# A change to a kernel

A Trainium2 kernel in raw Bass. Each change is traced through the code before it is run; then its result is given, and at the end why.

## The inputs

From the reference program:

~~~python
D_MODEL = 1024
BATCH = 1
SEQ = 128
DEPTH = 1
DEC_BATCH = 1
DEC_SEQ = 512
PAST_LEN = 128
GRID_W = 64
H_ATT = 8
HEAD_DIM = 64
D_ATT = H_ATT * HEAD_DIM
D_HYENA = 512
D_MIX = D_ATT + D_HYENA
D_IN = 3 * D_ATT + 3 * D_HYENA
NA_ROWS = 8
NA_COLS = 16
Q_BLOCK = 128
SHORT_CONV = 3
FILTER_BANDS = 16
EMB_DIM = 1 + 2 * FILTER_BANDS
FILTER_FF = 64
DECAY_TARGET = 1e-2
FAST_DECAY_PCT = 0.3
SLOW_DECAY_PCT = 1.5
MIN_DECAY = math.log(DECAY_TARGET) / SLOW_DECAY_PCT
MAX_DECAY = math.log(DECAY_TARGET) / FAST_DECAY_PCT
N_GROUPS = 4
EXPERTS_PER_GROUP = 4
N_EXPERTS = N_GROUPS * EXPERTS_PER_GROUP
TOP_K = 2
D_EXPERT = 512
N_MOD = 6
EPS = 1e-6
NEG_INF = -1e30
kernel_name = "hybrid_na_hyena_hmoe_diffusion_step"
f32 = jnp.float32
~~~

The reference program's inputs, by name, type and shape:

~~~text
x_prompt: float32 [1, 128, 1024]
x_sample: float32 [1, 512, 1024]
cache_k: float32 [1, 1, 128, 8, 64]
cache_v: float32 [1, 1, 128, 8, 64]
c: float32 [1, 1024]
c_ctx: float32 [1024]
w_ada: float32 [1, 1024, 6144]
b_ada: float32 [1, 6144]
norm1_g: float32 [1, 1024]
w_in: float32 [1, 1024, 3072]
rpb: float32 [1, 8, 15, 31]
conv_w: float32 [1, 3, 1536]
conv_b: float32 [1, 1536]
filt_w1: float32 [1, 33, 64]
filt_b1: float32 [1, 64]
filt_w2: float32 [1, 64, 64]
filt_b2: float32 [1, 64]
filt_w3: float32 [1, 64, 1024]
filt_freq: float32 [1, 64]
hyena_skip: float32 [1, 512]
gnorm_att: float32 [1, 512]
gnorm_hyena: float32 [1, 512]
w_out: float32 [1, 1024, 1024]
norm2_g: float32 [1, 1024]
router_grp_w: float32 [1, 1024, 4]
router_grp_b: float32 [1, 4]
router_exp_w: float32 [1, 1024, 16]
router_exp_b: float32 [1, 16]
w_gate: float32 [1, 16, 1024, 512]
w_up: float32 [1, 16, 1024, 512]
w_down: float32 [1, 16, 512, 1024]
final_g: float32 [1024]
~~~

## The kernel

This version passes the check below. Parts that the changes do not touch are left out, as marked.

~~~python
import math
from contextlib import ExitStack
import numpy as np
import concourse.bass as bass
from concourse import mybir
F32 = mybir.dt.float32
F16 = mybir.dt.float16
F32R = mybir.dt.float32r
I32 = mybir.dt.int32
U32 = mybir.dt.uint32
ALU = mybir.AluOpType
ACT = mybir.ActivationFunctionType
AX = mybir.AxisListType.X
P = 128
D = 1024
KT = D // P
LAT, CTX = 512, 128
TOK = LAT + CTX
NT = TOK // P
CT = NT - 1
H, DH = 8, 64
CH = 512
CB = CH // P
GRID_W, NA_ROWS, NA_COLS = 64, 8, 16
ROWS = LAT // GRID_W
FF, EMB = 64, 33
NG, EPG = 4, 4
NE = NG * EPG
FE = 512
# ... lines 30 to 35 left out
PI_C = float(np.float32(TWO_PI - PI_A - PI_B))
CAP = 128
QW = 1024
# ... lines 39 to 46 stand in the diff
    jobs = []
    turn = [0]
    def add(name, eng, bank=None):
        if bank is None:
            bank = turn[0] % 6
            turn[0] += 1
        jobs.append((name, bank, eng))
    for layer in range(2):
        for i in range(2):
# ... lines 56 to 67 stand in the diff
            add(("kf", kt, ri), "act")
    for k in range(KT):
# ... lines 70 to 76 left out
    for t in range(NT):
        add(("zT", t), "act")
# ... lines 79 to 86 stand in the diff
    for c in "qk":
        for cb in range(CB):
            add((c, cb), "act")
# ... lines 90 to 95 stand in the diff
    units = [(b, h) for b in range(NT) for h in range(H)]
    for u in range(-2, len(units) + 1):
# ... lines 98 to 106 left out
    turn[0] = 0
# ... lines 108 to 119 left out
JOBS = psum_jobs()
JOB = {name: i for i, (name, _, _) in enumerate(JOBS)}
# ... lines 122 to 130 stand in the diff
PROJ = [(w, next(i for i, c in enumerate(CHUNKS) if c == ("win", w))) for w in HY + [WQ, WK, WV]]
WIN_KB = [[167, 171, 140, 178], [182, 186, 190, 194], [167, 171, 140, 178],
          [147, 151, 155, 159], [163, 167, 188, 192], [171, 178, 182, 163]]
HYROW = range(3)
def last_jobs():
    seen, out = 0, []
    for c in CHUNKS:
        if c[0] == "dft":
# ... lines 139 to 145 stand in the diff
            out.append(("wh", NT - 1, c[1]))
        elif c[1] in HY:
# ... lines 148 to 151 left out
LAST_JOB = last_jobs()
# ... lines 153 to 155 left out
def program(nc, a, outs):
    ctx = ExitStack()
    with ctx:
        def sb(name, shape, dt=F32):
            return ctx.enter_context(nc.sbuf_tensor(name, shape, dt))
        def sem(name):
            return ctx.enter_context(nc.semaphore(name))
        bank = [ctx.enter_context(nc.psum_tensor(f"bank{i}", [P, 512], F32)) for i in range(8)]
        KB = 256
        def part(name, kb, shape, dt=F32R):
# ... lines 166 to 177 left out
        slot = [part(f"slot{i}", kb, [P, 4 * QW], F32)[:, :] for i, kb in enumerate(slot_kb)]
        WL = [part(f"WL{i}", kb, [P, 4, QW]) for i, kb in enumerate(slot_kb)]
        big = sb("big", [P, 198 * KB])
        def at(kb, *shape):
            n = int(np.prod(shape))
            v = big[:, int(kb * KB):int(kb * KB) + n]
            if len(shape) == 1:
                return v
            names = "abcd"[:len(shape)]
            return v.rearrange(f"p ({' '.join(names)}) -> p {' '.join(names)}",
                               **{x: s for x, s in zip(names[1:], shape[1:])})
        x = at(64, NT, D)
# ... lines 190 to 200 stand in the diff
        z = at(114.25, CB, UW)
        x0 = at(124.5, CB, UW)
# ... lines 203 to 212 left out
        base = at(145, H, NA_ROWS, 3 * NA_COLS)
# ... lines 214 to 231 left out
        gt2 = at(116, 2, D)
        fg = at(124, D)
# ... lines 234 to 256 stand in the diff
        tri = sb("tri", [P, P])
        iota = sb("iota", [P, P], F16)
        tid = sb("tid", [P, NT], F16)
        rw = sb("rw", [P, KT, NG + NE])
        rb = sb("rb", [P, NG + NE])
        ss = sb("ss", [P, 8, NT])
        rmx = sb("rmx", [P, 4])
# ... lines 264 to 272 stand in the diff
        over = sb("over", [1, 1], I32)
        rsh = sb("rsh", [P, 2, NT])
        sel = at(160, 2, NT, P // 2).bitcast(F16)
        idx = sb("idx", [P, 2], I32)
        m_dram = nc.dram_tensor("m_scratch", [2, 6 * D], F32).ap()
# ... lines 278 to 282 left out
        drained = {"act": sem("act_bank_drained"), "dve": sem("dve_bank_drained")}
        chunk_in = [sem(f"chunk_in{i}") for i in range(NRING)]
# ... lines 285 to 292 stand in the diff
        cond_ok = sem("cond_ok")
        sin_arg, sin_ok = sem("sin_arg"), sem("sin_ok")
        filt_ok = sem("filt_ok")
# ... lines 296 to 307 left out
        n_rt, h2_ok = sem("n_rt"), sem("h2_ok")
        h2_out = [sem("h2_out0"), sem("h2_out1")]
# ... lines 310 to 316 stand in the diff
        gather_go = sem("gather_go")
        sel_ok, idx_full, idx_ok = sem("sel_ok"), sem("idx_full"), sem("idx_ok")
# ... lines 319 to 328 left out
        g2row_in, pn_ok = sem("g2row_in"), sem("probs_normed")
# ... lines 330 to 334 left out
        def full(eng, *name):
            eng.wait_ge(pe_full, JOB[name] + 1)
            return bank[JOBS[JOB[name]][1]]
        def have(eng, *name):
            eng.wait_ge(drained[JOBS[JOB[name]][2]], ORD[name])
        def drain(ins, *name):
            return ins.then_inc(drained[JOBS[JOB[name]][2]], 1)
# ... lines 342 to 370 left out
        def turned_h2(act, b):
            for g in range(2):
# ... lines 373 to 375 left out
                drain(act.copy(h2T[:, b % 2, 4 * g:4 * g + 4, :].rearrange("p a b -> p (a b)"), bk[:, :]), "h2T", b, g)
        def chunk_src(c):
            if c[0] == "dft":
# ... lines 379 to 388 stand in the diff
        def _(sp):
# ... lines 390 to 412 stand in the diff
            wg, wu, wd = a["w_gate"], a["w_up"], a["w_down"]
            def load_expert(e, s, ended=None):
                for j, w in enumerate((wg, wu, wd)):
                    if ended is not None:
                        sp.wait_ge(used[j], ended * 4)
                    src = w[bass.ds(e, 1), :, :] if not isinstance(e, int) else w[e:e + 1, :, :]
                    n = 512 if j < 2 else 1024
                    src = src.rearrange("a (k p) n -> p (a k) n", p=P)
# ... lines 421 to 424 left out
            sp.wait_ge(h2_ok, NT)
# ... lines 426 to 429 left out
            sp.wait_ge(route_ok, 1)
# ... lines 431 to 436 left out
            for t in range(NT):
                sp.wait_ge(f_ok, t + 1)
                sp.dma_start(outs["y"][t * P:(t + 1) * P, :], x[:, t, :]).then_inc(f_out, 16)
            sp.wait_ge(f_out, 16 * NT)
            sp.wait_ge(kv_out, 32)
        @block.gpsimd
        def _(pool):
            n_chain = [0]
            def link(ins):
# ... lines 446 to 451 stand in the diff
            link(pool.memset(ones[:, :], 1.0))
            link(pool.affine_select(out=tri[:, :], in_=ones[:, :], compare_op=ALU.is_gt, fill=0.0,
# ... lines 454 to 459 left out
            pool.dma_start(maskb[:, :, :], a["maskb"]).then_inc(in_small, 16)
# ... lines 461 to 466 left out
            link(pool.memset(Tm, 0.0))
            pool.wait_ge(in_small, 5 * 16)
# ... lines 469 to 475 stand in the diff
                    for dst, v, s_in in ((gt1[:, c, :], 2, gt1_in), (G2[:, c, :], 4, g2_in), (SH2[c], 3, sh2_in)):
                        pool.dma_start(dst, m_dram[c:c + 1, v * D:(v + 1) * D].rearrange("a n -> (a n)")
                                       .partition_broadcast(P)).then_inc(s_in, 16)
            for u in range(CT * H):
# ... lines 480 to 484 left out
                for j, t in enumerate(kts):
# ... lines 486 to 490 left out
                    last = pool.tensor_tensor(out, in0, in1, ALU.add)
                last.then_inc(tm_ok, 1)
# ... lines 493 to 550 left out
            for t in range(NT):
                pool.wait_ge(f_b, t + 1)
                pool.tensor_tensor(yb[:, t, :], yb[:, t, :], gt2[:, t // CT, :], ALU.mult).then_inc(f_c, 1)
        @block.scalar
        def _(act):
            n_chain = [0]
            def link(ins):
                n_chain[0] += 1
                ins.then_inc(act_chain, 1)
                act.wait_ge(act_chain, n_chain[0])
            act.dma_start(cond[:, :, :], a["cond"]).then_inc(in_cond, 16)
            act.dma_start(craw, a["ck"]).then_inc(in_ctx, 16)
            act.dma_start(g1c[:, :], a["g1c"]).then_inc(in_cond, 16)
# ... lines 564 to 583 stand in the diff
                                    accum_out=ss[:, 0, t:t + 1]))
            act.wait_ge(consts_ok, 2)
            act.activation(ss[:, 1, :], ss[:, 0, :], ACT.Sqrt, bias=epsb[:, :]).then_inc(x_rt, 1)
            for kt in range(NT):
                for ri, K in enumerate((KR, KI)):
                    b = full(act, "kf", kt, ri)
                    drain(act.copy(K[:, kt, :], b[:, :]), "kf", kt, ri)
# ... lines 591 to 596 left out
            for k in range(KT):
                have(act, "xT", k)
                act.copy(hTh[:, k, 0:LAT], hT[:, k, 0:LAT]).then_inc(hTh_ok, 1)
# ... lines 600 to 602 left out
            act.copy(hTh[:, :, LAT:TOK], hT[:, :, LAT:TOK]).then_inc(hTh_ok, 1)
            for c in range(3):
                for cb in range(CB):
# ... lines 606 to 610 left out
                    dst = ustrip[:, cb, 1:1 + LAT].rearrange("p (r b c) -> p b r c", r=ROWS, c=NA_COLS)
                    drain(act.copy(dst, b[:, :].rearrange("p (b r c) -> p b r c", r=ROWS, c=NA_COLS)), "hy", c, cb)
# ... lines 613 to 617 left out
                drain(act.copy(ustrip[:, :, LAT + 2:LAT + 2 + CTX],
                               b[:, :].rearrange("p (a n) -> p a n", n=CTX)), "hyp", c)
                have(act, "hyp", c)
                for cb in range(CB):
                    dst = (z[:, cb], ctmp[:, cb % 2], x0[:, cb])[c][:, 0:UW - 3]
# ... lines 623 to 626 left out
            for t in range(NT):
# ... lines 628 to 645 stand in the diff
            for cb in range(CB):
# ... lines 647 to 652 left out
            for cb in range(CB):
                act.activation(hyoT[:, cb, :], hyoT[:, cb, :], ACT.Copy, scale=chn[:, 1, cb:cb + 1]).then_inc(hg_ok, 1)
            have(act, "invp")
            act.dma_start(cv, a["cv"]).then_inc(in_ctx, 16)
            for ch, dst, scale in (("q", QT, DH ** -0.5), ("k", KTt, 1.0)):
                for cb in range(CB):
                    b = full(act, ch, cb)
                    drain(act.activation(dst[:, cb, 0:LAT], b[:, :], ACT.Copy, scale=scale), ch, cb)
# ... lines 661 to 664 left out
                if ch == "k":
# ... lines 666 to 671 stand in the diff
            b = full(act, "nk")
            drain(act.copy(nkb, b[:, :]), "nk")
            have(act, "nk")
            act.dma_start(outs["v"], V[:, CT, :]).then_inc(kv_out, 16)
            act.dma_start(outs["k"], nkb).then_inc(kv_out, 16)
            def exps(u):
# ... lines 678 to 682 left out
                act.activation(pr[:, u % 2, 0:n], sc[:, u % 2, 0:n], ACT.Exp, bias=nmx[:, u % 4:u % 4 + 1],
                               accum_out=rsum[:, u % 4:u % 4 + 1]).then_inc(p_ok, 1)
            def probs_turned(u):
# ... lines 686 to 689 left out
                drain(act.copy(PT[:, u % 2, 0:nk, :].rearrange("p a b -> p (a b)"), b[:, 0:nk * P]), "pt", u)
# ... lines 691 to 782 left out
        def _(dve):
            n_chain = [0]
            def link(ins):
                n_chain[0] += 1
# ... lines 787 to 844 stand in the diff
            for r in range(3):
                win_low(dve, 0, r)
            def input_low(k):
                dve.wait_ge(hTh_ok, k + 1)
                part = (slice(None), k, slice(0, LAT)) if k < KT else (slice(None), slice(None), slice(LAT, TOK))
                dve.tensor_tensor(hTl[part], hT[part], hTh[part].bitcast(F32), ALU.subtract).then_inc(hTl_ok, 1)
            for k in range(KT):
                b = full(dve, "xT", k)
                drain(dve.tensor_scalar(hT[:, k, 0:LAT], b[:, :], mcol[:, 0, k, 0:1], mcol[:, 1, k, 0:1],
# ... lines 854 to 856 left out
            for g in range(2):
# ... lines 858 to 862 left out
                drain(ins, "xTp", g)
# ... lines 864 to 866 left out
            for lo, hi in ((0, 1), (LAT + 1, LAT + 2), (UW - 2, UW)):
                dve.memset(ustrip[:, :, lo:hi], 0.0).then_inc(strip_ok, 1)
            n = 0
            for c in range(3):
# ... lines 871 to 873 left out
                for cb in range(CB):
                    n += 1
                    dst = (z[:, cb], ctmp[:, cb % 2], x0[:, cb])[c][:, 0:UW - 3]
# ... lines 877 to 883 left out
                    if c == 1:
                        dve.tensor_tensor(z[:, cb, 0:UW - 3], z[:, cb, 0:UW - 3], dst, ALU.mult).then_inc(z_ok, 1)
            for kt in range(NT):
# ... lines 887 to 891 left out
                drain(dve.tensor_tensor(yi, re[:, :], KI[:, kt, :], ALU.mult), "uf", kt, 0)
                im = full(dve, "uf", kt, 1)
                link(dve.tensor_tensor(ytmp[:, 0, :], im[:, :], KI[:, kt, :], ALU.mult))
                drain(dve.tensor_tensor(ytmp[:, 1, :], im[:, :], KR[:, kt, :], ALU.mult), "uf", kt, 1)
                have(dve, "uf", kt, 1)
# ... lines 897 to 908 stand in the diff
                drain(dve.scalar_tensor_tensor(out=t1[:, cb % 2, 0:LAT], in0=z[:, cb, 0:LAT], scalar=chn[:, 0, cb:cb + 1],
# ... lines 910 to 916 left out
            for cb in range(CB):
                ins = dve.scalar_tensor_tensor(out=t1[:, cb % 2, cb // 2 * P:cb // 2 * P + P], in0=z[:, cb, LAT + 1:LAT + 1 + CTX],
                                               scalar=chn[:, 0, cb:cb + 1], in1=b[:, cb * P:(cb + 1) * P],
                                               op0=ALU.mult, op1=ALU.add)
            drain(ins, "invp")
            have(dve, "invp")
            for cb in range(CB):
                dve.tensor_tensor(hyoT[:, cb, LAT:TOK], t1[:, cb % 2, cb // 2 * P:cb // 2 * P + P],
                                  x0[:, cb, LAT + 1:LAT + 1 + CTX], ALU.mult).then_inc(hyo_ok, 1)
# ... lines 926 to 930 left out
            b = full(dve, "hst")
# ... lines 932 to 937 stand in the diff
                b = full(dve, "s", u)
# ... lines 939 to 943 left out
                else:
                    dve.wait_ge(tm_ok, CT * H)
                drain(dve.tensor_tensor_reduce(sc[:, u % 2, 0:n], b[:, 0:n], Tm[:, u % 3, 0:n], 1.0, -3.0e38,
# ... lines 947 to 950 left out
            def normed(u):
# ... lines 952 to 955 left out
                dve.tensor_scalar(pr[:, u % 2, 0:n], pr[:, u % 2, 0:n], rinv[:, c], None, ALU.mult).then_inc(pn_ok, 1)
# ... lines 957 to 1074 left out
            def rows_low(n):
                for g in range(2):
                    dve.wait_ge(xh_ok, n * 2 + (g + 1))
                    part = slice(4 * g, 4 * g + 4)
# ... lines 1079 to 1170 left out
        def _(pe):
            def open_bank(*name):
                j = JOB[name]
                prev = [q for q in range(j) if JOBS[q][1] == JOBS[j][1]]
                if prev:
                    have(pe, *JOBS[prev[-1]][0])
                return bank[JOBS[j][1]]
            def close(ins):
                ins.then_inc(pe_full, 1)
            def group(out, terms, start=True):
                for i, (l, r) in enumerate(terms):
                    ins = pe.matmul(out, l, r, start=(i == 0), stop=(i == len(terms) - 1))
                return ins
            def chunk(c, again=0):
                i = FIRST_USE[c][again]
                pe.wait_ge(chunk_in[i % NRING], 16 * (i // NRING + 1))
                return slot[i % NRING]
# ... lines 1188 to 1218 stand in the diff
                    for cb in range(CB):
# ... lines 1220 to 1238 stand in the diff
                for ri, src in enumerate((s_flt, d_flt)):
                    b = open_bank("kf", kt, ri)
# ... lines 1241 to 1268 left out
            def win_parts(c, k, lo, hi):
                cols = slice(k % 2 * 512 + lo, k % 2 * 512 + hi)
# ... lines 1271 to 1273 left out
            def project(job, jobp, c):
# ... lines 1275 to 1279 left out
                pe.wait_ge(hTl_ok, KT + 1)
                for cb in range(CB):
                    ins = split_group(b[:, cb * P:(cb + 1) * P],
                                      [(win_parts(c, k, cb * P, (cb + 1) * P), input_parts(k, LAT, TOK))
                                       for k in range(KT)])
# ... lines 1285 to 1290 stand in the diff
                lo = t * P if t < CT else LAT + 1
                for cb in range(CB):
# ... lines 1293 to 1296 left out
            for kt in range(NT):
                for ri in range(2):
                    b = open_bank("uf", kt, ri)
                    if kt < CT:
# ... lines 1301 to 1308 stand in the diff
                b = open_bank("inv", cb)
                close(group(b[:, :], [(Y[:, kt, cb * P:(cb + 1) * P], F[:, ri, kt, :])
                                      for ri, Y in enumerate((YR, YI)) for kt in range(CT)]))
            b = open_bank("invp")
            for cb in range(CB):
                ins = group(b[:, cb * P:(cb + 1) * P], [(Y[:, CT, cb * P:(cb + 1) * P], dftp[:, 2 + ri, :])
# ... lines 1315 to 1326 stand in the diff
                                            for k in range(KT)], 5 if t == 0 else None))
            have(pe, "kp")
# ... lines 1329 to 1352 left out
            def values(u):
                b, h = u // H, u % H
                cols = slice(h * DH, (h + 1) * DH)
# ... lines 1356 to 1426 left out
            def step(p, i, s, m=None):
# ... lines 1428 to 1430 left out
                for w, freed in ((0, sil_ok), (1, hid_ok)):
# ... lines 1432 to 1434 left out
                    for r in range(4):
                        pe.wait_ge(low_ok[w], n * 4 + (r + 1))
                        for k in range(2):
                            cols = slice(k * FE, (k + 1) * FE)
# ... lines 1439 to 1450 left out
                if m != 0:
# ... lines 1452 to 1454 left out
                    for f in range(FE // P):
                        pe.wait_ge(low_ok[2], (n - 1) * 4 + (f + 1))
                        for half in range(2):
                            cols = slice(half * 512, (half + 1) * 512)
# ... lines 1459 to 1480 left out
def constants():
    f = np.float32
    feats, decs = [], []
    lo, hi = math.log(1e-2) / 1.5, math.log(1e-2) / 0.3
    deltas = np.abs(np.linspace(lo, hi, CH))
    fb = np.linspace(1e-4, 15, 16)[:, None]
    for L in (LAT, CTX):
        t = np.linspace(0.0, 1.0, L)[None, :]
# ... lines 1489 to 1496 stand in the diff
        th = 2 * np.pi * ((2 * k + 1) * n % (4 * L)) / (4 * L)
        return np.cos(th), -np.sin(th)
# ... lines 1499 to 1501 left out
    dft = np.stack([np.stack([tiles(c), tiles(s)], 1).reshape(P, -1),
                    np.stack([tiles(c.T / LAT), tiles(s.T / LAT)], 1).reshape(P, -1)])
    c, s = transforms(CTX)
    dftp = np.stack([c, s, c.T / CTX, s.T / CTX], 1)
    maskb = np.full((P, 3, 3 * NA_COLS), -1e30)
    for kind, b in enumerate((0, 1, LAT // P - 1)):
        for p in range(P):
            qc = b * NA_COLS + p % NA_COLS
            cs = min(max(qc - NA_COLS // 2, 0), GRID_W - NA_COLS)
            kc = (b - 1) * NA_COLS + np.arange(3 * NA_COLS)
# ... lines 1512 to 1518 stand in the diff
def kernel(**inp):
    import concourse.bacc as bacc
    from concourse.bass_utils import run_bass_kernel_spmd
# ... lines 1522 to 1527 stand in the diff
    shifted = np.stack([padded[:, :, NA_COLS - 1 - c:4 * NA_COLS - 1 - c] for c in range(NA_COLS)], 0)
    arrays = {
# ... lines 1530 to 1542 stand in the diff
        **constants(),
    }
# ... lines 1545 to 1558 left out
~~~

## The check

Each version is built for the chip and then run in the instruction-level simulator with its race detector on. The run must end, and the outputs must be finite and agree with the reference within bounds. A version can fail by a data race, a semaphore race, a deadlock, NaN or inf, wrong values, a read of memory that it has not written, or a refusal by the build. The simulator fills memory that was never written with NaN and refuses most reads of bytes that still belong to an earlier tile.

## Change 1, to the kernel above

~~~diff
--- before.py
+++ after.py
@@ -39,8 +39,9 @@
 HALVES = 2
 WQ, WK, WV, WX0, WX1, WVH = range(6)
 HY = [WVH, WX1, WX0]
-NA_FIRST = 4
-N_ADA = 12
+ADA_GROUPS, ADA_PARTS = 3, 4
+AW = 2048
+QUAD = 32
 def key_tiles(b):
     return [t for t in (b - 1, b, b + 1) if 0 <= t < CT] if b < CT else []
 def psum_jobs():
@@ -56,12 +57,10 @@
             add((f"mlp{layer + 1}", i), "dve")
         if layer == 0:
             add(("ckT",), "act")
-        add(("ada", layer), "dve")
     for t in range(NT):
         for d in range(2):
             add(("filt", t, d), "dve")
-    for j in range(2, NA_FIRST):
-        add(("ada", j), "dve")
+    add(("ada", 0), "dve", 7)
     add(("mcol",), "dve", 6)
     for kt in range(NT):
         for ri in range(2):
@@ -79,8 +78,7 @@
     for kt in range(NT):
         for ri in range(2):
             add(("uf", kt, ri), "dve")
-    for j in range(NA_FIRST, N_ADA):
-        add(("ada", j), "dve")
+    add(("ada", 1), "dve", 7)
     for cb in range(CB):
         add(("inv", cb), "dve")
     add(("invp",), "dve")
@@ -90,6 +88,8 @@
         add((c + "p",), "act")
         if c == "q":
             add(("hst",), "dve")
+        else:
+            add(("ada", 2), "dve", 7)
     for t in range(NT):
         add(("V", t), "act")
     add(("nk",), "act")
@@ -122,9 +122,9 @@
 ORD = {}
 for _name, _bank, _eng in JOBS:
     ORD[_name] = 1 + sum(1 for n in ORD if JOBS[JOB[n]][2] == _eng)
-CHUNKS = ([("ada", j) for j in range(NA_FIRST)] + [("dft",)] + [("win", c) for c in HY] + [("dft",)]
-          + [("ada", j) for j in range(NA_FIRST, N_ADA)] + [("idft",)]
-          + [("win", c) for c in (WQ, WK, WV)] + [("wout", n) for n in range(2)])
+CHUNKS = ([("ada", 0, 0), ("ada", 0, 1), ("dft",), ("ada", 0, 2), ("ada", 0, 3)] + [("win", c) for c in HY]
+          + [("ada", 1, 0), ("ada", 1, 1), ("dft",), ("ada", 1, 2), ("ada", 1, 3), ("ada", 2, 0), ("idft",), ("win", WQ),
+             ("ada", 2, 1), ("ada", 2, 2), ("win", WK), ("ada", 2, 3), ("win", WV)] + [("wout", n) for n in range(2)])
 NRING = 4
 NCH = len(CHUNKS)
 ESLOTS = 6
@@ -139,7 +139,7 @@
             out.append(("kf", CT - 1, 1) if seen == 0 else ("uf", CT - 1, 1))
             seen += 1
         elif c[0] == "ada":
-            out.append(c)
+            out.append(("ada", c[1]) if c[2] == ADA_PARTS - 1 else None)
         elif c[0] == "idft":
             out.append(("inv", CB - 1))
         elif c[0] == "wout":
@@ -190,11 +190,10 @@
         s_flt, d_flt = at(104, NT, CH), at(114, NT, CH)
         dec = at(124, NT, CH)
         zf = at(134, TOK)
-        mw3 = at(136.5, 2 * CH)
+        mw3 = at(136.5, 2, CH)
         mh = [at(140.5, TOK), at(143, TOK)]
         KR, KI = at(147, NT, CH), at(157, NT, CH)
         mtmp = [at(167, TOK), at(169.5, TOK)]
-        fbuf = at(172, 2, CH)
         xn = at(178, NT, D)
         UW = 644
         ustrip = at(104, CB, UW)
@@ -234,23 +233,21 @@
         ya, yb = at(0, NT, D), at(20, NT, D)
         sqd = at(147, D)
         ident = sb("ident", [P, P])
-        b_buf = [at(147, 2, 512)[0:2], at(104, 2, 512)[0:2]]
-        mrow = [at(151, 2, 512)[0:2], at(108, 2, 512)[0:2]]
-        g2row = at(112, 512)[0:2]
+        b_buf = [at(147, 512), at(135, 512), at(135, 512)]
+        mrow = [at(149, 512), at(137, 512), at(137, 512)]
+        g2row = at(145, 512)
         ckT = sb("ckT", [P, CB, P])
         craw = at(176, CH)
         cv = at(196, CH)
         cond = sb("cond", [P, KT, 2])
-        scond = sb("scond", [P, KT, 2])
-        csig = sb("csig", [P, KT, 2])
+        scond = sb("scond", [P, KT, QUAD])
         mcol = sb("mcol", [P, 2, KT, 2])
         g1c = sb("g1c", [P, KT])
         cwb = sb("cwb", [P, 3, CB, 4])
         chn = sb("chn", [P, 3, CB])
-        mlp_c = sb("mlp_c", [FF, 3])
-        mlp_f = sb("mlp_f", [FF, 2])
-        w12 = sb("w12", [FF, 2, FF])
-        bmask = sb("bmask", [P, NT])
+        mraw = sb("mraw", [P, KT, 2])
+        mlp_c = sb("mlp_c", [P, 3])
+        w12 = sb("w12", [FF, 3, FF])
         maskb = sb("maskb", [P, 3, 3 * NA_COLS])
         dftp = sb("dftp", [P, 4, P])
         ones = sb("ones", [P, P])
@@ -264,9 +261,9 @@
         nmx = sb("nmx", [P, 4])
         rsum = sb("rsum", [P, 4])
         rinv = sb("rinv", [P, 4])
-        lg = sb("lg", [P, NT, NG + NE])
+        lg = at(157, NT, NG + NE)
         R = at(151, 16, NT, NE)
-        rankm = sb("rankm", [P, NT, NE])
+        rankm = at(162.5, NT, NE)
         posf = sb("posf", [P, 2, NT])
         posi = sb("posi", [P, 2, NT], I32)
         wts = sb("wts", [P, 2, NT])
@@ -285,8 +282,10 @@
         in_mlp, in_dec, in_cond, in_small, in_x, in_base, in_ctx = (
             sem(n) for n in ("in_mlp", "in_dec", "in_cond", "in_small", "in_x", "in_base", "in_ctx"))
         in_dft = sem("in_dft")
-        b_in = [sem("b_ada_in0"), sem("b_ada_in1")]
-        m_out = [sem("m_row_out0"), sem("m_row_out1")]
+        b_in = [sem(f"b_ada_in{i}") for i in range(ADA_GROUPS)]
+        m_out = [sem("m_row_out1"), sem("m_row_out2")]
+        ada_used, scond_ok = sem("ada_chunk_used"), sem("scond_cleared")
+        w3n_ok = sem("w3_negated")
         gt1_in, g2_in, sh2_in, tail_in = sem("gt1_in"), sem("g2_in"), sem("sh2_in"), sem("tail_in")
         act_chain, dve_chain, pool_chain = sem("act_chain"), sem("dve_chain"), sem("pool_chain")
         consts_ok = sem("consts_ok")
@@ -310,7 +309,6 @@
         route_e, route_a, route_ok = sem("route_exp_arg"), sem("route_exp_ok"), sem("route_ok")
         ew_in = [sem(f"expert_w_in{i}") for i in range(ESLOTS)]
         epsb = sb("epsb", [P, 1])
-        mrow_used = sem("mod_row_turned")
         att_ok = sem("att_ok")
         assigned, shifted = sem("assigned"), sem("ranks_shifted")
         g2_done = sem("gain2_done")
@@ -379,10 +377,12 @@
                 return a["dft"][0]
             if c[0] == "idft":
                 return a["dft"][1]
-            w = {"ada": a["w_ada"], "win": a["w_in"], "wout": a["w_out"]}[c[0]]
+            if c[0] == "ada":
+                return a["w_ada"][c[2] * 2 * P:(c[2] + 1) * 2 * P, c[1] * AW:(c[1] + 1) * AW].rearrange("(k p) n -> p k n", p=P)
+            w = {"win": a["w_in"], "wout": a["w_out"]}[c[0]]
             return w[:, c[1] * 512:(c[1] + 1) * 512].rearrange("(k p) n -> p k n", p=P)
         def chunk_view(i):
-            return slot[i % NRING].rearrange("p (k n) -> p k n", n=512)
+            return slot[i % NRING].rearrange("p (k n) -> p k n", n=AW if CHUNKS[i][0] == "ada" else 512)
         pairs = NE // 2
         block = ctx.enter_context(nc.Block())
         @block.sync
@@ -390,23 +390,30 @@
             sp.dma_start(zf[0:EMB, :], a["zf"]).then_inc(in_mlp, 16)
             sp.dma_start(w12[0:EMB, 0, :], a["w1"]).then_inc(in_mlp, 16)
             sp.dma_start(w12[:, 1, :], a["w2"]).then_inc(in_mlp, 16)
+            sp.dma_start(w12[:, 2, :], a["w2"]).then_inc(in_mlp, 16)
             sp.dma_start(mlp_c[:, :], a["mlp_c"]).then_inc(in_mlp, 16)
-            sp.dma_start(mw3[0:FF, :], a["w3"]).then_inc(in_mlp, 16)
+            sp.dma_start(mw3[0:FF, 0, :], a["w3"][:, 0:CH]).then_inc(in_mlp, 16)
+            sp.dma_start(mw3[0:FF, 1, :], a["w3"][:, 0:CH]).then_inc(in_mlp, 16)
+            sp.dma_start(mw3[FF:P, 0, :], a["w3"][:, CH:2 * CH]).then_inc(in_mlp, 16)
             def load_chunk(i):
                 if i >= NRING:
-                    full(sp, *LAST_JOB[i - NRING])
+                    c = CHUNKS[i - NRING]
+                    if c[0] == "ada" and c[2] < ADA_PARTS - 1:
+                        sp.wait_ge(ada_used, c[1] * (ADA_PARTS - 1) + c[2] + 1)
+                    else:
+                        full(sp, *LAST_JOB[i - NRING])
                 src = chunk_src(CHUNKS[i])
                 if len(src.shape) == 2:
                     src = src.rearrange("p (k n) -> p k n", n=512)
                 sp.dma_start(chunk_view(i), src).then_inc(chunk_in[i % NRING], 16)
             load_chunk(0)
             sp.dma_start(dec, a["dec"].rearrange("(t p) n -> p t n", p=P)).then_inc(in_dec, 16)
-            sp.dma_start(bmask[:, :], a["bmask"]).then_inc(in_dec, 16)
             load_chunk(1)
+            load_chunk(2)
             sp.dma_start(x, a["x"].rearrange("(t p) n -> p t n", p=P)).then_inc(in_x, 16)
-            load_chunk(2)
+            load_chunk(3)
             sp.dma_start(dftp[:, :, :], a["dftp"]).then_inc(in_dft, 16)
-            for i in range(3, NCH):
+            for i in range(4, NCH):
                 load_chunk(i)
             full(sp, "V", NT - 1)
             sp.dma_start(x, a["x"].rearrange("(t p) n -> p t n", p=P)).then_inc(in_x, 16)
@@ -446,6 +453,7 @@
                 n_chain[0] += 1
                 ins.then_inc(pool_chain, 1)
                 pool.wait_ge(pool_chain, n_chain[0])
+            pool.memset(scond[:, :, :], 0.0).then_inc(scond_ok, 1)
             link(pool.memset(ident[:, :], 0.0))
             link(pool.affine_select(out=ident[:, :], in_=ident[:, :], compare_op=ALU.not_equal, fill=1.0,
                                     base=0, pattern=[[-1, P]], channel_multiplier=1))
@@ -469,7 +477,7 @@
             pool.wait_ge(in_base, 16 * ROWS)
             def load_modulations():
                 for q in m_out:
-                    pool.wait_ge(q, 8 * (N_ADA - NA_FIRST))
+                    pool.wait_ge(q, 64)
                 have(pool, "V", NT - 1)
                 full(pool, "hst")
                 for c in range(2):
@@ -564,20 +572,18 @@
             act.dma_start(cwb[:, :, :, :], a["cwb"]).then_inc(in_cond, 16)
             act.dma_start(chn[:, :, :], a["chn"]).then_inc(in_cond, 16)
             act.wait_ge(in_cond, 64)
-            act.activation(scond[:, :, :], cond[:, :, :], ACT.Silu).then_inc(cond_ok, 1)
-            def load_bias(j):
-                r = 0 if j < NA_FIRST else 1
-                act.dma_start(b_buf[r][:, j % 2, :], a["b2"][:, j * 512:(j + 1) * 512]).then_inc(b_in[j % 2], 16)
+            act.wait_ge(scond_ok, 1)
+            act.activation(scond[:, :, 0:2], cond[:, :, :], ACT.Silu).then_inc(cond_ok, 1)
+            def load_bias(g):
+                act.dma_start(b_buf[g], a["b_ada"][g]).then_inc(b_in[g], 16)
             load_bias(0)
-            load_bias(1)
             for layer in range(2):
+                n = (FF, P)[layer]
                 act.wait_ge(sin_arg, layer + 1)
-                act.activation(mh[layer][0:FF, :], mtmp[0][0:FF, :], ACT.Sin).then_inc(sin_ok, 1)
+                act.activation(mh[layer][0:n, :], mtmp[0][0:n, :], ACT.Sin).then_inc(sin_ok, 1)
                 if layer == 0:
                     b = full(act, "ckT")
                     drain(act.copy(ckT[:, :, :].rearrange("p a b -> p (a b)"), b[:, :]), "ckT")
-                have(act, "ada", layer)
-                load_bias(layer + 2)
             act.wait_ge(in_x, 16)
             for t in range(NT):
                 link(act.activation(xn[:, t, :], x[:, t, :], ACT.Square, scale=1.0 / 32.0,
@@ -628,18 +634,15 @@
                 b = full(act, "zT", t)
                 drain(act.copy(zt[:, t, :], b[:, :]), "zT", t)
             act.wait_ge(conv_ok, 3 * CB)
-            load_bias(4)
-            load_bias(5)
-            act.dma_start(g2row, a["g2r"][:, 0:512]).then_inc(g2row_in, 16)
-            for j in range(NA_FIRST, N_ADA):
-                have(act, "ada", j)
-                if j in (8, 9):
-                    act.wait_ge(g2_done, j - 7)
-                act.dma_start(m_dram[:, j * 512:(j + 1) * 512], mrow[1][:, j % 2, :]).then_inc(m_out[j % 2], 16)
-                if j + 2 < N_ADA:
-                    load_bias(j + 2)
-                if j == 8:
-                    act.dma_start(g2row, a["g2r"][:, 512:1024]).then_inc(g2row_in, 16)
+            load_bias(1)
+            act.dma_start(g2row, a["g2r"]).then_inc(g2row_in, 16)
+            def store_rows(g):
+                for q in range(4):
+                    n = (4 * g + q) * 512
+                    act.dma_start(m_dram[:, n:n + 512], mrow[g][q * QUAD:q * QUAD + 2, :]).then_inc(m_out[g - 1], 16)
+            have(act, "ada", 1)
+            store_rows(1)
+            load_bias(2)
             act.wait_ge(y_ok, NT)
             for r in range(4):
                 win_high(act, 3, r)
@@ -666,6 +669,10 @@
                     win_high(act, 5, 3)
                 drain(act.activation(dst[:, :, LAT:TOK], b[:, :].rearrange("p (a n) -> p a n", n=CTX), ACT.Copy,
                                      scale=scale), ch + "p")
+            act.wait_ge(g2_done, 1)
+            store_rows(2)
+            act.wait_ge(m_out[0], 64)
+            act.wait_ge(m_out[1], 64)
             for t in range(NT):
                 b = full(act, "V", t)
                 drain(act.copy(V[:, t, :], b[:, :]), "V", t)
@@ -787,58 +794,57 @@
                 ins.then_inc(dve_chain, 1)
                 dve.wait_ge(dve_chain, n_chain[0])
             dve.memset(epsb[:, :], EPS).then_inc(consts_ok, 1)
-            dve.wait_ge(in_mlp, 80)
-            def ada(j):
-                r = 0 if j < NA_FIRST else 1
-                dve.wait_ge(b_in[j % 2], 16 * (j // 2 + 1))
-                if 2 <= j < NA_FIRST:
-                    dve.wait_ge(mrow_used, j - 1)
-                if j >= NA_FIRST + 2:
-                    dve.wait_ge(m_out[j % 2], 16 * ((j - NA_FIRST) // 2))
-                b = full(dve, "ada", j)
-                m = mrow[r][:, j % 2, :]
-                drain(dve.tensor_tensor(m, b[0:2, :], b_buf[r][:, j % 2, :], ALU.add), "ada", j)
-                if j in (8, 9):
-                    dve.wait_ge(g2row_in, 16 * (j - 7))
-                    have(dve, "ada", j)
-                    dve.scalar_tensor_tensor(out=m, in0=m, scalar=1.0, in1=g2row, op0=ALU.add, op1=ALU.mult)\
+            dve.wait_ge(in_mlp, 128)
+            dve.tensor_scalar(mw3[FF:P, 1, :], mw3[FF:P, 0, :], -1.0, None, ALU.mult).then_inc(w3n_ok, 1)
+            def ada(g):
+                dve.wait_ge(b_in[g], 16)
+                b = full(dve, "ada", g)
+                m = mrow[g]
+                if g == 2:
+                    dve.wait_ge(m_out[0], 64)
+                drain(dve.tensor_tensor(m, b[:, :], b_buf[g], ALU.add), "ada", g)
+                if g == 2:
+                    dve.wait_ge(g2row_in, 16)
+                    have(dve, "ada", g)
+                    rows = slice(0, 2 * QUAD)
+                    dve.scalar_tensor_tensor(out=m[rows], in0=m[rows], scalar=1.0, in1=g2row[rows], op0=ALU.add, op1=ALU.mult)\
                        .then_inc(g2_done, 1)
             for layer in range(2):
-                v, k = mtmp[0][0:FF, :], mtmp[1][0:FF, :]
+                n = (FF, P)[layer]
+                v, k = mtmp[0][0:n, :], mtmp[1][0:n, :]
                 if layer:
                     dve.wait_ge(sin_ok, 1)
                 for i, (lo, hi) in enumerate(((0, LAT), (LAT, TOK))):
                     b = full(dve, f"mlp{layer + 1}", i)
-                    drain(dve.tensor_scalar(v[:, lo:hi], b[0:FF, 0:hi - lo], mlp_c[:, layer:layer + 1], mlp_c[:, 2:3],
+                    drain(dve.tensor_scalar(v[:, lo:hi], b[0:n, 0:hi - lo], mlp_c[0:n, layer:layer + 1], mlp_c[0:n, 2:3],
                                             ALU.add, ALU.mult), f"mlp{layer + 1}", i)
                 have(dve, f"mlp{layer + 1}", 1)
                 link(dve.tensor_scalar(k, v, 1.0 / TWO_PI, ROUND, ALU.mult, ALU.add))
                 link(dve.tensor_scalar(k, k, ROUND, None, ALU.subtract))
                 for part in (PI_A, PI_B, PI_C):
                     link(dve.scalar_tensor_tensor(out=v, in0=k, scalar=-part, in1=v, op0=ALU.mult, op1=ALU.add))
-                dve.tensor_scalar(v, v, 3.1415925, -3.1415925, ALU.min, ALU.max).then_inc(sin_arg, 1)
-                ada(layer)
-            dve.wait_ge(in_dec, 32)
+                last = dve.tensor_scalar(v, v, 3.1415925, -3.1415925, ALU.min, ALU.max)
+                if layer:
+                    link(last)
+                    link(dve.memset(v[FF:P, 0:1], 0.0))
+                    last = dve.memset(v[FF:P, LAT:LAT + 1], 0.0)
+                last.then_inc(sin_arg, 1)
+            dve.wait_ge(in_dec, 16)
             for t in range(NT):
-                b = full(dve, "filt", t, 0)
-                drain(dve.tensor_tensor(fbuf[:, 0, :], b[:, :], dec[:, t, :], ALU.mult), "filt", t, 0)
-                b = full(dve, "filt", t, 1)
-                drain(dve.scalar_tensor_tensor(out=fbuf[:, 1, :], in0=b[:, :], scalar=bmask[:, t:t + 1],
-                                               in1=dec[:, t, :], op0=ALU.mult, op1=ALU.mult), "filt", t, 1)
-                have(dve, "filt", t, 1)
-                dve.tensor_tensor(s_flt[:, t, :], fbuf[:, 0, :], fbuf[:, 1, :], ALU.add).then_inc(filt_ok, 1)
-                dve.tensor_tensor(d_flt[:, t, :], fbuf[:, 0, :], fbuf[:, 1, :], ALU.subtract).then_inc(filt_ok, 1)
-                dve.wait_ge(filt_ok, 2 * t + 2)
-            for j in range(2, NA_FIRST):
-                ada(j)
+                for d, dst in enumerate((s_flt, d_flt)):
+                    b = full(dve, "filt", t, d)
+                    drain(dve.tensor_tensor(dst[:, t, :], b[:, :], dec[:, t, :], ALU.mult), "filt", t, d)
+            ada(0)
             dve.wait_ge(in_cond, 64)
             b = full(dve, "mcol")
-            mc = b[:, 0:4 * KT].rearrange("p (v k c) -> p v k c", v=2, c=2)
-            link(dve.tensor_copy(mcol[:, 1], mc[:, 0]))
-            drain(dve.scalar_tensor_tensor(out=mcol[:, 0], in0=mc[:, 1], scalar=1.0,
-                                           in1=g1c[:, :].unsqueeze(2).broadcast_to([P, KT, 2]),
-                                           op0=ALU.add, op1=ALU.mult), "mcol")
+            mc = b[:, :].rearrange("p (q v h r) -> p v h q r", q=4, v=2, r=QUAD)
+            for v, dst in ((0, mcol[:, 1]), (1, mraw[:, :, :])):
+                ins = dve.tensor_copy(dst.rearrange("p (h q) c -> p h q c", q=4), mc[:, v, :, :, 0:2])
+            drain(ins, "mcol")
             have(dve, "mcol")
+            link(dve.scalar_tensor_tensor(out=mcol[:, 0], in0=mraw[:, :, :], scalar=1.0,
+                                          in1=g1c[:, :].unsqueeze(2).broadcast_to([P, KT, 2]),
+                                          op0=ALU.add, op1=ALU.mult))
             dve.wait_ge(x_rt, 1)
             dve.reciprocal(ss[:, 2, :], ss[:, 1, :]).then_inc(x_rs, 1)
             have(dve, "kf", NT - 1, 1)
@@ -897,12 +903,9 @@
                 link(dve.tensor_tensor(yr, yr, ytmp[:, 0, :], ALU.subtract))
                 dve.tensor_tensor(yi, yi, ytmp[:, 1, :], ALU.add).then_inc(y_ok, 1)
                 dve.wait_ge(y_ok, kt + 1)
-            for j in range(NA_FIRST, N_ADA):
-                ada(j)
+            ada(1)
             for r in range(4):
                 win_low(dve, 3, r)
-            for q in m_out:
-                dve.wait_ge(q, 8 * (N_ADA - NA_FIRST))
             perm = "p (b r c) -> p r b c"
             for cb in range(CB):
                 b = full(dve, "inv", cb)
@@ -932,6 +935,7 @@
             drain(dve.tensor_copy(ss[:, 5, :], b[:, 0:NT]), "hst")
             have(dve, "hst")
             dve.tensor_copy(rsh[:, 1, :], ss[:, 5, :]).then_inc(hrt, 1)
+            ada(2)
             for r in range(4):
                 win_low(dve, 5, r)
             def scores(u):
@@ -1188,31 +1192,27 @@
             def turn(out, src):
                 return pe.transpose(out, src, ident[:, :])
             pe.wait_ge(consts_ok, 2)
-            def ada(j):
-                W = chunk(("ada", j)).rearrange("p (k n) -> p k n", n=512)
-                b = open_bank("ada", j)
-                close(group(b[0:2, :], [(scond[:, k, :], W[:, k, :]) for k in range(KT)]))
-            def col(j):
-                if j == 0:
-                    open_bank("mcol")
-                have(pe, "ada", j)
-                b = bank[JOBS[JOB[("mcol",)]][1]]
-                for q in range(4):
-                    o = (4 * j + q) * 2
-                    ins = pe.matmul(b[:, o:o + 2], mrow[0][:, j % 2, q * P:(q + 1) * P], ident[0:2, 0:2],
-                                    start=True, stop=True)
-                if j < NA_FIRST - 1:
-                    ins.then_inc(mrow_used, 1)
+            def ada(g, part):
+                W = chunk(("ada", g, part)).rearrange("p (k n) -> p k n", n=AW)
+                b = open_bank("ada", g) if part == 0 else bank[7]
+                for k in range(2):
+                    for q in range(4):
+                        rows = slice(q * QUAD, (q + 1) * QUAD)
+                        ins = pe.matmul(b[rows, :], scond[:, 2 * part + k, :], W[:, k, q * 512:(q + 1) * 512],
+                                        start=part + k == 0, stop=part == ADA_PARTS - 1 and k == 1)
+                if part == ADA_PARTS - 1:
+                    close(ins)
                 else:
-                    close(ins)
-            pe.wait_ge(in_mlp, 80)
+                    ins.then_inc(ada_used, 1)
+            pe.wait_ge(in_mlp, 128)
             for layer in range(2):
-                src, k = (zf, EMB) if layer == 0 else (mh[0], FF)
+                src, k, w, n = (zf, EMB, w12[0:EMB, 0, :], FF) if layer == 0 else (mh[0], FF, w12[:, 1:3, :], P)
+                w = w if layer == 0 else w.rearrange("p a b -> p (a b)")
                 if layer:
                     pe.wait_ge(sin_ok, 1)
                 for i, (lo, hi) in enumerate(((0, LAT), (LAT, TOK))):
                     b = open_bank(f"mlp{layer + 1}", i)
-                    close(pe.matmul(b[0:FF, 0:hi - lo], w12[0:k, layer, :], src[0:k, lo:hi], start=True, stop=True))
+                    close(pe.matmul(b[0:n, 0:hi - lo], w, src[0:k, lo:hi], start=True, stop=True))
                 if layer == 0:
                     pe.wait_ge(in_ctx, 16)
                     b = open_bank("ckT")
@@ -1220,19 +1220,21 @@
                         ins = turn(b[:, cb * P:(cb + 1) * P], craw[:, cb * P:(cb + 1) * P])
                     close(ins)
                     pe.wait_ge(cond_ok, 1)
-                ada(layer)
+                ada(0, layer)
             pe.wait_ge(sin_ok, 2)
+            pe.wait_ge(w3n_ok, 1)
             for t in range(NT):
                 for d in range(2):
                     b = open_bank("filt", t, d)
-                    close(pe.matmul(b[:, :], mh[1][0:FF, t * P:(t + 1) * P], mw3[0:FF, d * CH:(d + 1) * CH],
-                                    start=True, stop=True))
-            for j in range(2):
-                col(j)
-            for j in range(2, NA_FIRST):
-                ada(j)
-                col(j)
-            pe.wait_ge(filt_ok, 2 * NT)
+                    close(pe.matmul(b[:, :], mh[1][:, t * P:(t + 1) * P], mw3[:, d, :], start=True, stop=True))
+            for part in range(2, ADA_PARTS):
+                ada(0, part)
+            have(pe, "ada", 0)
+            b = open_bank("mcol")
+            for q in range(4):
+                ins = turn(b[:, q * P:(q + 1) * P], mrow[0][:, q * P:(q + 1) * P])
+            close(ins)
+            have(pe, "filt", NT - 1, 1)
             F = chunk(("dft",)).rearrange("p (a t k) -> p a t k", a=2, k=LAT)
             pe.wait_ge(in_dft, 16)
             for kt in range(NT):
@@ -1285,6 +1287,8 @@
                 close(ins)
             for c in range(3):
                 project(("hy", c), ("hyp", c), c)
+                if c < 2:
+                    ada(1, c)
             pe.wait_ge(z_ok, CB)
             for t in range(NT):
                 b = open_bank("zT", t)
@@ -1301,8 +1305,9 @@
                         close(group(b[:, :], [(F[:, ri, t, kt * P:(kt + 1) * P], zt[:, t, :]) for t in range(CT)]))
                     else:
                         close(pe.matmul(b[:, :], dftp[:, ri, :], zt[:, CT, :], start=True, stop=True))
-            for j in range(NA_FIRST, N_ADA):
-                ada(j)
+            ada(1, 2)
+            ada(1, 3)
+            ada(2, 0)
             pe.wait_ge(y_ok, NT)
             F = chunk(("idft",)).rearrange("p (a t k) -> p a t k", a=2, k=LAT)
             for cb in range(CB):
@@ -1315,12 +1320,15 @@
                                                         for ri, Y in enumerate((YR, YI))])
             close(ins)
             project(("q",), ("qp",), 3)
+            ada(2, 1)
+            ada(2, 2)
             b = open_bank("hst")
             pe.wait_ge(hsum_ok, 1)
             for t in range(NT):
                 ins = pe.matmul(b[:, t:t + 1], sq[:, 0, t * P:(t + 1) * P], ones[:, 0:1], start=True, stop=True)
             close(ins)
             project(("k",), ("kp",), 4)
+            ada(2, 3)
             for t in range(NT):
                 b = open_bank("V", t)
                 close(split_group(b[:, :], [(input_parts(k, t * P, (t + 1) * P), win_parts(5, k, 0, 512))
@@ -1489,8 +1497,6 @@
         w = 2.0 * np.pi * np.arange(L)[None, :] / L
         feats.append(np.concatenate([t, np.cos(fb * w), -np.sin(fb * w)], axis=0))
         decs.append(np.exp(-t.T * deltas[None, :]))
-    bmask = np.ones((P, NT))
-    bmask[0, 0] = bmask[0, CT] = 0.0
     def transforms(L):
         n, k = np.arange(L)[:, None], np.arange(L)[None, :]
         th = np.pi * ((2 * k + 1) * n % (4 * L)) / (2 * L) * 1.0
@@ -1512,7 +1518,7 @@
             maskb[p, kind, (kc >= cs) & (kc < cs + NA_COLS)] = 0.0
     return {
         "zf": np.concatenate(feats, 1).astype(f), "dec": np.concatenate(decs, 0).astype(f),
-        "bmask": bmask.astype(f), "dft": dft.astype(f), "dftp": dftp.astype(f), "maskb": maskb.astype(f),
+        "dft": dft.astype(f), "dftp": dftp.astype(f), "maskb": maskb.astype(f),
         "iota": np.tile(np.arange(P, dtype=np.float16), (P, 1)),
         "tid": (np.arange(NT)[None, :] * P + np.arange(P)[:, None]).astype(np.float16),
     }
@@ -1522,6 +1528,11 @@
     g = {k: np.asarray(v) for k, v in inp.items()}
     def cols(v):
         return v.reshape(-1, P).T
+    def quads(v):
+        out = np.zeros((v.shape[0], P, 512), np.float32)
+        for q in range(v.shape[1]):
+            out[:, q * QUAD:q * QUAD + 2, :] = v[:, q, None, :]
+        return out
     latent = g["x_sample"][0].reshape(ROWS, CT, NA_COLS, D).transpose(1, 0, 2, 3).reshape(LAT, D)
     taps = np.stack([*g["conv_w"][0], g["conv_b"][0]], 0)
     padded = np.pad(g["rpb"][0], ((0, 0), (0, 0), (NA_COLS, NA_COLS)))
@@ -1530,13 +1541,13 @@
         "x": np.concatenate([latent, g["x_prompt"][0]], 0),
         "cond": np.stack([cols(g["c"][0]), cols(g["c_ctx"])], 2),
         "ck": g["cache_k"][0, 0].reshape(CTX, CH), "cv": g["cache_v"][0, 0].reshape(CTX, CH),
-        "w_ada": g["w_ada"][0], "b2": np.broadcast_to(g["b_ada"], (2, 6 * D)), "w_in": g["w_in"][0],
+        "w_ada": g["w_ada"][0], "b_ada": quads(g["b_ada"][0].reshape(ADA_GROUPS, 4, 512)), "w_in": g["w_in"][0],
         "w_out": g["w_out"][0], "w_gate": g["w_gate"][0], "w_up": g["w_up"][0], "w_down": g["w_down"][0],
-        "g1c": cols(g["norm1_g"][0]), "g2r": np.broadcast_to(g["norm2_g"], (2, D)), "fg": g["final_g"],
+        "g1c": cols(g["norm1_g"][0]), "g2r": quads(g["norm2_g"][0].reshape(1, 2, 512))[0], "fg": g["final_g"],
         "cwb": np.stack([taps[:, (c - WX0) * CH:(c - WX0 + 1) * CH].reshape(4, CB, P).transpose(2, 1, 0) for c in HY], 1),
         "chn": np.stack([cols(g["hyena_skip"][0]), cols(g["gnorm_hyena"][0]), cols(g["gnorm_att"][0])], 1),
         "w1": g["filt_w1"][0], "w2": g["filt_w2"][0], "w3": g["filt_w3"][0],
-        "mlp_c": np.stack([g["filt_b1"][0], g["filt_b2"][0], g["filt_freq"][0]], 1),
+        "mlp_c": np.tile(np.stack([g["filt_b1"][0], g["filt_b2"][0], g["filt_freq"][0]], 1), (2, 1)),
         "rw": np.concatenate([g["router_grp_w"][0], g["router_exp_w"][0]], 1),
         "rb": np.concatenate([g["router_grp_b"][0], g["router_exp_b"][0]], 0),
         "rpb": shifted.reshape(NA_COLS, H, -1),
~~~

### Trace

1. Hunks in order.
- Constants: `ADA_GROUPS, ADA_PARTS = 3, 4`, `AW = 2048`, `QUAD = 32`.
- Jobs: three ada jobs, all bank 7, replace twelve on rotating banks.
- `CHUNKS` and `last_jobs`: ada chunks interleaved; partial chunks give `None`.
- Buffers: `mw3` 3-D, `fbuf` gone, `b_buf`/`mrow`/`g2row` on 128 partitions, `scond` 32 wide, `mraw`, `w12` and `mlp_c` enlarged, `lg` and `rankm` moved.
- Semaphores: `b_in` ×3, `m_out` 16 per store, `ada_used`, `scond_ok`, `w3n_ok`; `mrow_used` gone.
- SP: MLP loads, waits for partial chunks, three chunks before `x`.
- Pool: `scond` memset, `m_out` target 64.
- ACT: Silu on columns 0:2, `load_bias`, `store_rows`, waits before V.
- DVE: `ada`, two-copy MLP layer, direct filters, `mcol`.
- PE: quadrant matmuls, doubled MLP, K=128 filters, transposes for `mcol`.
- Host: `quads`, tiled `mlp_c`, no `bmask`.

2. PE close order against job order. PE closes mlp1 ×2, ckT, mlp2 ×2, filt ×10, ada0, mcol, kf, then uf, ada1, inv, invp, q, qp, hst, k, kp, ada2, V. The list has the same order. DVE drains filt, ada0, mcol; uf, ada1, inv; hst, ada2. `ORD` agrees.

3. Does the ring jam? Chunks: 0 ada00, 1 ada01, 2 dft, 3 ada02, 4 ada03, 5–7 win, 8 ada10, 9 ada11, 10 dft, 11 ada12, 12 ada13, 13 ada20, 14 idft, 15 WQ, 16 ada21, 17 ada22, 18 WK, 19 ada23, 20 WV, 21–22 wout. PE uses 3 and 4 before 2. Load 4 waits `ada_used` 1 and load 5 waits 2, both met by parts 0 and 1. Load 6 waits kf, which PE reaches without chunk 6. Load 7 waits 0·3+2+1 = 3.

4. Middle and end. Loads 12, 13, 15 wait `ada_used` 4, 5, 6; 14 waits uf; 16 waits ada1; 17 waits 7; 18 waits inv; 19 waits the Q projection's last job; 20 and 21 wait 8 and 9. Every awaited use precedes PE's first need of the new chunk. The bodies of `win_high` and `win_low` are left out, but their indices come from `PROJ`, which is computed from `CHUNKS`.

5. PSUM accumulation across other work. `start=part + k == 0` gives one start per quadrant, into `b[rows, :]` with rows 0, 32, 64, 96. Could one quadrant's start erase another's partial sum? The Trainium skill (PSUM) states that on trn2 the zero region is bank × written quadrants; M is 32, so each start covers only its own. Interleaved jobs lie on banks 0–5. `open_bank("ada", g)` waits for the previous ada drain before reuse.

6. Weights and shapes. A chunk is 2·2048 = 4096 floats, exactly `4 * QW`. Rows `c[2]*256` pair with `scond[:, 2*part+k, :]`. Output 512 columns fill one bank. Stationary columns 2–31 are zero by the pool memset, and ACT waits `scond_ok` before Silu.

7. `mcol`. Transpose q puts source quadrant Q at column q·128+Q·32+r. `(q v h r)` gives Q = 2v+h, and the destination index h·4+q is the k block. v=0 is shift, v=1 is scale. `mraw` is read after `have(dve, "mcol")`; the last copy's increment comes later in the same DVE queue.

8. Overlay 147–151. `b_buf[0]`/`mrow[0]` share bytes with KR. ACT's first KR write follows `full(act, "kf", 0, 0)`; that count includes mcol, and PE waited for the ada0 drain. Closed.

9. Filter fold. Lower weights are w3's backward half, then its negative, so K=128 gives sum and difference. Masking needs hidden columns 0 and 512 zero on partitions 64–127: both memsets follow `link(last)`, and the second carries `sin_arg`. Loads number 8, so 128 is right. `w3n_ok` guards the negated copy. `w12[:, 1:3, :]` flattens to 128 adjacent columns. `have(pe, "filt", NT - 1, 1)` replaces `filt_ok`.

10. Overlay 135–139. x0 ends at 124.5+10.06 = 134.56. ACT loads bias 1 after `conv_ok` 12. Bias 2 goes over bias 1 after `have(act, "ada", 1)`, and DVE overwrites `mrow` only after `m_out[0]` 64. ACT waits `g2_done` before storing group 2, and both stores before V. Each group makes 4 stores of 16, hence 64. The waits require the full totals, so shared completion increments leave no ambiguous intermediate value.

11. Does `base` hit `g2row`? `base` is 3072 floats, 145–157; `g2row` is 145–147 and is read by `ada(2)`. The base load and its wait are left out. WQ's parts lie at 147–163, so the load must already follow the Q projection, but that alone would not cover this read. If it waits on V, the order holds: DVE runs `ada(2)` before `win_low(dve, 5, r)`, and the V matmuls consume those parts. The printed lines do not decide this place.

12. Gain rows. Quadrants 0 and 1 of group 2 are columns 4096–5119, which is v=4, and `quads` puts norm2 there. `rows` is 0:64 for all operands. `have(dve, "ada", g)` precedes the in-place update. Stores take rows q·32 to q·32+2, at columns (4g+q)·512.

13. `R` ends at 156; `lg` starts at 157; `sel` is 160–162.5; `rankm` starts at 162.5. These do not overlap. Other late tenants are left out.

14. Deadlock at the end: ACT waits `g2_done`, which needs ada2; PE closes it after kp, and its chunk 19 needs only the Q projection's last job. ACT's kp drain precedes the wait, so nothing circles.

15. Weighing. No printed line gives a failure. The riskiest new access is `g2row` at 145 beside `base`, closed if the unseen base load follows V; the 135 overlay is closed by ACT's `m_out` waits. The forecast is a pass, with a data race as the alternative.

Verdict before the run: it passes the check (chance of passing: 70 in 100).

### Result

The version was refused by the build.

~~~text
AssertionError: ran out of SBUF while allocating tensor over (dt.int32[1, 1]); need 4B, have 24B (base=229320, top=229344)
  line 1564, in kernel: program(nc, a, outs)
  line 270, in program: over = sb("over", [1, 1], I32)
  line 160, in sb: return ctx.enter_context(nc.sbuf_tensor(name, shape, dt))
~~~

## Trying a fix

At `over`, 229344 - 229320 leaves 24 bytes, yet the 4-byte request is refused; the start is likely rounded to 32 bytes, which would be the top itself. The change spends the room in `sb` calls before it. Per partition `scond` grows by 960 bytes, `w12` by 256, and `mraw` adds 64: 1280. Dropping `csig`, `mlp_f`, `bmask`, `lg` and `rankm` returns 64 + 8 + 20 + 400 + 320 = 812. The net growth is 468. The unchanged `rsh`, `idx` and `epsb` still follow, so a repair must return at least the growth, not 4 bytes. `scond` is needed until `ada(2, 3)`, but `w12` only until the second MLP layer. Its 768 bytes fit at 172, where the change removed `fbuf`, between `mtmp` and `craw`.

~~~diff
--- before.py
+++ after.py
@@ -248,5 +248,5 @@
         mraw = sb("mraw", [P, KT, 2])
         mlp_c = sb("mlp_c", [P, 3])
-        w12 = sb("w12", [FF, 3, FF])
+        w12 = at(172, 3, FF)[0:FF]
         maskb = sb("maskb", [P, 3, 3 * NA_COLS])
         dftp = sb("dftp", [P, 4, P])
~~~

Separate allocations shrink by 768 bytes, 300 below the passing version, so `over` and what follows should fit. `w12` covers 172 to 172.75; the projection parts at 171 come later, after the `kf` waits, hence after PE read `w12`. A left-out early tenant of 172 is unlikely, since `fbuf` lived there. The build stopped before any execution, so the open question of `g2row` at 145 against the load of `base` remains the main risk. Chance of passing: 62 in 100.

The patched version failed with a data race.

~~~text
RaceCondition: Single-core race (core 0)
WRITE(big) without proper synchronization with prior op WRITE(big) that updates g2row_in to 16, but this WRITE only waited on g2row_in >= 0. Both are SDMA packets (numbered per (queue, engine) ring, over the whole run, in the order their producers registered them): prior is packets on HWDGE queue of Activation (qActDynamicHW) engines 0,1,2,3,4,5,6,7,8,9,10,11,12,13,14,15 (#7 on engine 0); current is packets on SWDGE queue 0 (qPoolDynamic) engines 0,1,2,3,4,5,6,7,8,9,10,11,12,13,14,15 (#5 on engine 0): different DMA queues, and nothing but a waited semaphore orders packets across queues. Remedy [cut]
[cut]
~~~

### A second try, on top of the first

The first fault is gone: the kernel builds, and a second fault, which the refusal had hidden, now shows. The prior write is Activation's load of `g2row`, which raises `g2row_in` to 16. The current write is Pool's packet #5 on engine 0, likely the first load of `base`, whose issue is left out. The remedy text is cut. `base` starts at 145, and the change put `g2row = at(145, 512)` on its first 2 KiB. Pool waits for nothing that shows the `g2row` load complete, so `base` may land first or replace gains that `ada(2)` has yet to read. Either the load of `base` must wait, or `g2row` must leave. `b_buf[2]` at 135 is free once the bias add has drained, so the gains can be loaded there then.

~~~diff
--- before.py
+++ after.py
@@ -236,5 +236,5 @@
         b_buf = [at(147, 512), at(135, 512), at(135, 512)]
         mrow = [at(149, 512), at(137, 512), at(137, 512)]
-        g2row = at(145, 512)
+        g2row = at(135, 512)
         ckT = sb("ckT", [P, CB, P])
         craw = at(176, CH)
@@ -636,5 +636,4 @@
             act.wait_ge(conv_ok, 3 * CB)
             load_bias(1)
-            act.dma_start(g2row, a["g2r"]).then_inc(g2row_in, 16)
             def store_rows(g):
                 for q in range(4):
@@ -670,4 +669,6 @@
                 drain(act.activation(dst[:, :, LAT:TOK], b[:, :].rearrange("p (a n) -> p a n", n=CTX), ACT.Copy,
                                      scale=scale), ch + "p")
+            have(act, "ada", 2)
+            act.dma_start(g2row, a["g2r"]).then_inc(g2row_in, 16)
             act.wait_ge(g2_done, 1)
             store_rows(2)
~~~

Activation now loads the gains only after the `ada` 2 drain, when bias 2 has been read; DVE waits `g2row_in` 16 before the gain step, and Activation waits `g2_done` before the V copies. No circle forms: the drain precedes DVE's wait, and the load needs nothing later from DVE. The count stays 16. The remaining risk is a left-out tenant of 135 to 137 that starts between the add and the gain step, or a further hidden fault. Chance of passing: 71 in 100.

The patched version passed the check.

The first run confirms that the space suffices, the second that the overlap race is gone; the version was not run on a chip. The patches cure both faults; the second gives up the early `g2row` load. A wait of Pool for `g2_done` before its write was not tried, and the printed lines do not show whether it would close a circle. "at least the growth" is false by the printed lines: `over`, `rsh`, `idx` and `epsb` need 56 bytes where 24 were left, 32 too few, or 160 too few with each rounded to 32 bytes, against a growth of 468. Naming `base`, and "come later" for Activation's parts, were guesses at left-out lines.

## Why change 1 failed

The deciding rule is the allocator's limit in the message; the Trainium skill (SBUF) gives about 208 KiB usable after the descriptor scratch. The narrower `scond` and `w12` kept the earlier version inside it.

The second fault's rule is in the Trainium skill (DMA): nothing orders DMAs across queues, so of two that write the same bytes the second must be ordered after the first one's completion. Here it must also come after `ada(2)` has read the gains. Before the change the gains lay at 112, clear of those bytes.

On a chip. The build refuses this version, so no program exists and nothing reaches a chip.

The trace in hindsight. No step added up the space. Step 1 noted "`scond` 32 wide" and "`w12` and `mlp_c` enlarged", and step 13 checked only overlaps inside `big`, so it was assumed that the allocations beside `big` still fit. The printed `sb` lines up to `wts` give 9870 B; with `big` that is 212622 B, and 212678 B with the four small tensors from `over` on. Against about 212,800 B this leaves only some 100 to 200 B before any rounding or unseen tensor, far inside the margin that calls for a byte count. Rounding each visible tensor to 32 B alone brings the sum to 212992 B, above the 212960 B that the message's top leaves if 16 KiB is scratch.

Step 15's "No printed line gives a failure" is false: the build stops at the printed line `over = sb("over", [1, 1], I32)`. Step 11 named the overlap of `g2row` and `base` and left it undecided; the first try's run shows the load of `g2row` in a race with a write by Pool, which is most likely the load of `base`. The patched version loads the gains over `b_buf[2]` instead, inside the stretch that step 10 had followed.

To carry over. When a change widens or adds SBUF tensors, add all allocations that are live at the same time in bytes, a large hand-placed block included, with each rounded up, down to the last small one, and compare with the usable partition. Moving some tensors into the block does not show that the net change fits. An overlap inside the block must be traced to the waits that order its accesses; where there are none, it calls for a wait or another place.
